# A change to a kernel

A Trainium2 kernel in Tile. Each change is traced through the code before it is run; then its result is given, and at the end why.

## The inputs

From the reference program:

~~~python
D_MODEL = 1024
BATCH = 1
SEQ = 512
DEPTH = 2
GRID_W = 64
HEAD_DIM = D_MODEL // 16
Q_BLOCK = 128
RMS_EPS = 1e-6
NEG_INF = -1e30
NA_HEADS = 4
NA_WIN_H = 8
NA_WIN_W = 16
DIFF_HEADS = 4
DIFF_QK_DIM = HEAD_DIM // 2
DIFF_V_DIM = HEAD_DIM
GQA_Q_HEADS = 4
GQA_KV_HEADS = 2
AXIAL_THETA = 10000.0
DIL_HEADS = 4
DIL_PAIRS = ((128, 1), (512, 4), (2048, 16))
ROPE_THETA = 500000.0
ROPE_FRACTION = 4
D_FF = ((8 * D_MODEL // 3 + 255) // 256) * 256
NA_W = NA_HEADS * HEAD_DIM
DIFF_QK_W = DIFF_HEADS * 2 * DIFF_QK_DIM
DIFF_V_W = DIFF_HEADS * DIFF_V_DIM
GQA_Q_W = GQA_Q_HEADS * HEAD_DIM
GQA_KV_W = GQA_KV_HEADS * HEAD_DIM
DIL_W = DIL_HEADS * HEAD_DIM
IN_SIZES = (NA_W, NA_W, NA_W, DIFF_QK_W, DIFF_QK_W, DIFF_V_W, GQA_Q_W, GQA_KV_W, GQA_KV_W, DIL_W, DIL_W, DIL_W)
IN_WIDTH = sum(IN_SIZES)
MIX_WIDTH = NA_W + DIFF_V_W + GQA_Q_W + DIL_W
kernel_name = 'hybrid_parallel_head_encoder'
~~~

The reference program's inputs, by name, type and shape:

~~~text
x: float32 [1, 512, 1024]
ffn1_norm: float32 [2, 1024]
ffn1_w_gate: float32 [2, 1024, 2816]
ffn1_w_up: float32 [2, 1024, 2816]
ffn1_w_down: float32 [2, 2816, 1024]
mix_norm: float32 [2, 1024]
w_in: float32 [2, 1024, 2816]
w_out: float32 [2, 1024, 1024]
na_q_norm: float32 [2, 64]
na_k_norm: float32 [2, 64]
na_rel_bias: float32 [2, 4, 15, 31]
diff_q_norm: float32 [2, 32]
diff_k_norm: float32 [2, 32]
diff_lambda_q1: float32 [2, 32]
diff_lambda_k1: float32 [2, 32]
diff_lambda_q2: float32 [2, 32]
diff_lambda_k2: float32 [2, 32]
diff_out_norm: float32 [2, 64]
gqa_q_norm: float32 [2, 64]
gqa_k_norm: float32 [2, 64]
dil_q_norm: float32 [2, 64]
dil_k_norm: float32 [2, 64]
ffn2_norm: float32 [2, 1024]
ffn2_w_gate: float32 [2, 1024, 2816]
ffn2_w_up: float32 [2, 1024, 2816]
ffn2_w_down: float32 [2, 2816, 1024]
~~~

## The kernel

This version passes the check below.

~~~python
import math
from contextlib import ExitStack
import numpy as np
import concourse.bass as bass
import concourse.tile as tile
from concourse import mybir
from concourse._compat import with_exitstack
F32 = mybir.dt.float32
F32R = mybir.dt.float32r
AF = mybir.ActivationFunctionType
ALU = mybir.AluOpType
AX = mybir.AxisListType
P = 128
D = 1024
S = 512
DEPTH = 2
F = 2816
NDC = D // P
EPS = 1e-6
BIG = 1e30
GRID_W = 64
RAW = 3
PIECES = 6
AHEAD = 4
NA, DF, GQ, DL = range(4)
ORDER = (NA, DF, DL, GQ)
ENDS = (1.0, 0.9, 0.97, 1.0)
WEIGHTS = (2.6, 4.0, 3.5, 3.5)
C_COLS = {}
_at = 0
for _n, _w in (
    ("ident", 128), ("hd", 2),
    ("dlc", 32), ("dls", 32), ("dfc", 16), ("dfs", 16), ("gqc", 128), ("gqs", 128),
    ("nam", 48), ("na0", 32), ("na3", 32), ("dl", 2048),
):
    C_COLS[_n] = (_at, _w)
    _at += _w
C_WIDTH = _at
C_STAY = C_COLS["dl"][0]
def constants():
    f = np.float32
    c = np.zeros((P, C_WIDTH), f)
    def put(name, a):
        at, w = C_COLS[name]
        c[:, at:at + w] = np.asarray(a, f).reshape(P, w)
    p = np.arange(P)
    put("ident", np.eye(P))
    put("hd", (p[:, None] // 64 == np.arange(2)[None, :]) / 64.0)
    pos = (np.arange(4)[:, None] * 16 + (p // 16) * GRID_W + p % 16).reshape(-1)
    delta = (pos[None, :] - pos[:, None]).reshape(4, P, S).transpose(1, 0, 2)
    n = np.zeros(delta.shape)
    for window, dil in ((128, 1), (512, 4), (2048, 16)):
        side = (window // 2) // dil
        n += (delta % dil == 0) & (np.abs(delta) <= side * dil)
    put("dl", np.where(n > 0, -np.log(np.maximum(n, 1.0)), BIG))
    def rope(pos, dim, theta):
        e = np.arange(0, dim, 2, dtype=f) / f(dim)
        inv = (f(1.0) / np.power(f(theta), e)).astype(f)
        ang = (pos.astype(f)[:, None] * inv[None, :]).astype(f)
        tiles = lambda a: a.astype(f).reshape(4, P, dim // 2).transpose(1, 0, 2)
        return tiles(np.cos(ang)), tiles(np.sin(ang))
    for name, dim in (("dl", 16), ("df", 8)):
        cs, sn = rope(pos, dim, 500000.0)
        put(name + "c", cs)
        put(name + "s", sn)
    rows, cols = rope(pos // GRID_W, 32, 10000.0), rope(pos % GRID_W, 32, 10000.0)
    for i, name in enumerate(("gqc", "gqs")):
        put(name, np.stack([rows[i], cols[i]], axis=1))
    for name, blk, first, width in (("nam", 1, 0, 48), ("na0", 0, 0, 32), ("na3", 3, 32, 32)):
        q = 16 * blk + p % 16
        lo = np.clip(q - 8, 0, 48)
        k = first + np.arange(width)
        inside = (k[None, :] >= lo[:, None]) & (k[None, :] < lo[:, None] + 16)
        put(name, np.where(inside, 0.0, BIG))
    return c
V_COLS = {}
_at = 0
for _n, _w in (
    ("na_q_norm", 64), ("na_k_norm", 64), ("diff_q_norm", 32), ("diff_k_norm", 32),
    ("gqa_q_norm", 64), ("gqa_k_norm", 64), ("dil_q_norm", 64), ("dil_k_norm", 64),
    ("diff_lambda_q1", 32), ("diff_lambda_k1", 32), ("diff_lambda_q2", 32), ("diff_lambda_k2", 32),
):
    V_COLS[_n] = (_at, _w)
    _at += _w
V_WIDTH = _at
class Step:
    def __init__(self, cost, go, src=None, aside=False, ahead=AHEAD):
        self.cost, self.go, self.src, self.aside, self.ahead = cost, go, src, aside, ahead
def weave(mains, fills, ends):
    out, at, prev = [], 0, 0
    placed = []
    for main, fill, end in zip(mains, fills, ends):
        upto = at + end * sum(x.cost for x in main)
        total = sum(x.cost for x in fill)
        done = 0
        for x in fill:
            placed.append((prev + (done + x.cost / 2) / total * (upto - prev), x))
            done += x.cost
        prev = upto
        at += sum(x.cost for x in main)
    at = 0
    for x in (x for main in mains for x in main):
        out.append(x)
        at += x.cost
        while placed and placed[0][0] <= at:
            out.append(placed.pop(0)[1])
    return out + [x for _, x in placed]
@with_exitstack
def encoder(ctx: ExitStack, tc: tile.TileContext, a: dict, out: bass.AP):
    nc = tc.nc
    PS = bass.MemoryType.PSUM
    pool = lambda name, bufs=1, **kw: ctx.enter_context(tc.tile_pool(name=name, bufs=bufs, **kw))
    cp = pool("cp")
    xp = pool("xp")
    wp = pool("wp")
    pp = pool("pp", 6)
    tp = pool("tp")
    ps = pool("ps", 1, space=PS)
    def psum(kind):
        return ps.tile([P, 512], F32, tag="ps" + kind, name="ps" + kind, bufs=2)
    pairs = [0]
    def two_banks():
        pairs[0] += 1
        return [psum(k) for k in ("aa", "bb", "cc", "dd")[(pairs[0] - 1) % 4]]
    cst = cp.tile([P, C_STAY], F32, name="cst")
    ident = cst[:, 0:P]
    gcol = cp.tile([P, 3 * DEPTH + 1, NDC], F32, name="gcol")
    ones = cp.tile([P, P], F32, name="ones")
    def C(name):
        at, w = C_COLS[name]
        return cst[:, at:at + w]
    X = [xp.tile([P, S], F32, name=f"X{c}") for c in range(NDC)]
    XH = [xp.tile([P, S], F32R, name=f"XH{c}") for c in range(NDC)]
    XL = [xp.tile([P, S], F32R, name=f"XL{c}") for c in range(NDC)]
    acc = xp.tile([P, S], F32, name="acc")
    def tmp(name, shape=(P, 512), dt=F32):
        return tp.tile(list(shape), dt, tag="t", name=name, bufs=4)
    def tiny(name, n, bufs=4):
        return tp.tile([P, n], F32, tag="y_" + name, name=name, bufs=bufs)
    def split(src, hi, lo, aside=False):
        nc.scalar.copy(hi, src)
        (nc.gpsimd if aside else nc.vector).tensor_tensor(out=lo, in0=src, in1=hi.bitcast(F32), op=ALU.subtract)
    def run(steps):
        pieces = [x.src + (x.aside,) for x in steps if x.src]
        blocks, left = [], {}
        for b, _, _, _ in pieces:
            if id(b) not in left:
                blocks.append(b)
            left[id(b)] = left.get(id(b), 0) + 1
        raws, ready = {}, []
        loaded, held = [0], [0]
        def place(b, tag="raw"):
            raws[id(b)] = wp.tile([P, b.shape[1], b.shape[2]], F32, tag="raw", name="raw", bufs=RAW) if tag == "raw" else \
                tp.tile([P, 4, 256], F32, tag="pt", name="raw0", bufs=4)
            loaded[0] += 1
            held[0] += tag == "raw"
            return raws[id(b)]
        def load():
            while loaded[0] < len(blocks) and held[0] < RAW:
                b = blocks[loaded[0]]
                nc.sync.dma_start(out=place(b), in_=b)
        firsts = [(b, place(b, ("raw", "pt")[i % 2])) for i, b in enumerate(blocks[:4])]
        for c0, c1 in ((0, 1), (1, 2), (2, 4), (4, 6), (6, 8)):
            for c in range(c0, c1):
                nc.sync.dma_start(out=X[c], in_=a["x"][c * P:(c + 1) * P, :])
            for i in range(2):
                b, raw = firsts[2 * (c0 // 4) + i]
                (nc.scalar if c0 == 0 and i == 0 else nc.sync).dma_start(out=raw[:, c0 % 4:c0 % 4 + c1 - c0, :], in_=b[:, c0 % 4:c0 % 4 + c1 - c0, :])
        load()
        used = 0
        for x in steps:
            used += x.src is not None
            while len(ready) < min(len(pieces), used + x.ahead):
                b, k, n, aside = pieces[len(ready)]
                w = raws[id(b)][:, k:k + n, :]
                hi, lo = (wp.tile([P, 2, b.shape[2]], F32R, tag=z, name=z, bufs=PIECES)[:, :n, :] for z in ("hi", "lo"))
                split(w, hi, lo, aside)
                ready.append((hi, lo))
                left[id(b)] -= 1
                if left[id(b)] == 0:
                    held[0] -= all(b is not blocks[i] for i in (1, 3))
                    load()
            if x.src:
                x.go(ready[used - 1])
            else:
                x.go()
    def rows(w, r0, n, c0, m):
        b = w[r0 * P:(r0 + n) * P, c0:c0 + m].rearrange("(c p) f -> p c f", p=P)
        return [(b, k, 2) for k in range(0, n, 2)]
    def mm3(o, lh, ll, rh, rl, start, stop, shared=False):
        nc.tensor.matmul(o, lh, rh, start=start, stop=False, skip_group_check=shared)
        nc.tensor.matmul(o, lh, rl, start=False, stop=False, skip_group_check=shared)
        nc.tensor.matmul(o, ll, rh, start=False, stop=stop, skip_group_check=shared)
    def feed_high(dc, g):
        nc.scalar.activation(out=XH[dc], in_=X[dc], func=AF.Copy, scale=gcol[:, g, dc:dc + 1])
    def feed_low(dc, g):
        gc = gcol[:, g, dc:dc + 1]
        nc.vector.scalar_tensor_tensor(out=XL[dc], in0=X[dc], scalar=gc, in1=XH[dc].bitcast(F32), op0=ALU.mult, op1=ALU.subtract)
    def square(dc):
        if dc == 0:
            nc.scalar.activation(out=acc, in_=X[dc], func=AF.Square)
        else:
            sq = tmp("sq")
            nc.scalar.activation(out=sq, in_=X[dc], func=AF.Square)
            nc.gpsimd.tensor_tensor(out=acc, in0=acc, in1=sq, op=ALU.add)
    def rsqrt_begin(src, n, scale):
        v, y = (tp.tile([P, n], F32, tag=f"rs{k}", name="rs" + k, bufs=3) for k in "vy")
        nc.vector.tensor_scalar(out=v, in0=src, scalar1=scale, scalar2=EPS, op0=ALU.mult, op1=ALU.add)
        nc.scalar.activation(out=y, in_=v, func=AF.Ln)
        nc.scalar.activation(out=y, in_=y, func=AF.Exp, scale=-0.5)
        return v, y
    def rsqrt_end(v, y, s, r=None, wide=None):
        nc.vector.scalar_tensor_tensor(out=s, in0=y, scalar=-0.5, in1=y, op0=ALU.mult, op1=ALU.mult)
        nc.vector.tensor_tensor(out=s, in0=s, in1=v, op=ALU.mult)
        o = y
        if wide is not None:
            nc.vector.tensor_tensor(out=y, in0=y, in1=r, op=ALU.mult)
            o = wide
            s, y = (z.unsqueeze(2).to_broadcast(wide.shape) for z in (s, y))
        nc.vector.scalar_tensor_tensor(out=o, in0=s, scalar=1.5, in1=y, op0=ALU.add, op1=ALU.mult)
        return o
    def rsqrt(src, n, scale):
        v, y = rsqrt_begin(src, n, scale)
        return rsqrt_end(v, y, tp.tile([P, n], F32, tag="rss", name="rss", bufs=2))
    def token_rstd(bank, preload=True):
        if preload:
            nc.scalar.preload_act_table_set("natural_log_exp_and_others")
        vps = psum(bank)
        for t in range(4):
            nc.tensor.matmul(vps[:, t:t + 1], acc[:, t * P:(t + 1) * P], ones[:, 0:1], start=True, stop=True)
        return rsqrt(vps[:, 0:4], 4, 1.0 / D)
    def ffn(l, names, g_next, last, first=False):
        wg, wu, wd = (a[n][l] for n in names)
        st = {}
        steps = []
        def rstd():
            st["y"] = token_rstd("d", not first)
        def spread():
            dg = tmp("dg", (P, 4, P))
            nc.vector.tensor_tensor(
                out=dg, in0=ident.unsqueeze(1).to_broadcast([P, 4, P]),
                in1=st["y"].unsqueeze(2).to_broadcast([P, 4, P]), op=ALU.mult)
            rps = psum("d")
            nc.tensor.matmul(rps, ones, dg.rearrange("p t q -> p (t q)"), start=True, stop=True)
            st["R"] = tp.tile([P, S], F32, tag="rv", name="R", bufs=1)
            nc.scalar.copy(st["R"], rps)
        def up_products(fp, wi, k0, src):
            def go(w):
                hi, lo = w
                if k0 == 0:
                    if (fp, wi) == (0, 0):
                        pairs[0] = 0
                    st[wi] = two_banks()
                for k in range(src[2]):
                    kc = k0 + k
                    for j in range(2):
                        mm3(st[wi][j], hi[:, k, j * P:(j + 1) * P], lo[:, k, j * P:(j + 1) * P],
                            XH[kc], XL[kc], kc == 0, kc == NDC - 1)
                if k0 + src[2] < NDC:
                    return
                if fp == 0:
                    st["late", wi] = lambda banks=st[wi]: finish_up(fp, wi, banks)
                else:
                    finish_up(fp, wi, st[wi])
            return Step(2600, go, src)
        def finish_up(fp, wi, banks):
            for j in range(2):
                if wi == 0:
                    g = st["g", j] = tmp("g")
                    nc.vector.tensor_tensor(out=g, in0=banks[j], in1=st["R"], op=ALU.mult)
                    nc.scalar.activation(out=g, in_=g, func=AF.Silu)
                else:
                    u = tmp("u")
                    nc.vector.tensor_tensor(out=u, in0=banks[j], in1=st["R"], op=ALU.mult)
                    nc.gpsimd.tensor_tensor(out=u, in0=st["g", j], in1=u, op=ALU.mult)
                    st["u", j] = u
            if wi:
                for j in range(2):
                    h = pp.tile([P, S], F32R, tag="ph", name="ph")
                    lo = pp.tile([P, S], F32R, tag="pl", name="pl")
                    split(st["u", j], h, lo)
                    st["p", fp + j] = h, lo
        def down_products(f0, nf, dp, k0, final, src):
            def go(w):
                hi, lo = w
                if final and not last and dp == k0 == 0 and g_next % 3 == 1:
                    pairs[0] = 1
                if k0 == 0:
                    st["d"] = two_banks()
                end = last and final and dp == NDC - 2 and k0 + 2 == nf
                order = [(k, j) for k in range(2) for j in range(2)]
                for k, j in sorted(order, key=lambda kj: kj[1]) if end else order:
                    kc = k0 + k
                    mm3(st["d"][j], hi[:, k, j * P:(j + 1) * P], lo[:, k, j * P:(j + 1) * P],
                        *st["p", f0 + kc], kc == 0, kc == nf - 1)
                if k0 + 2 == nf:
                    for j in range(2):
                        if last and final:
                            r = slice((dp + j) * P, (dp + j + 1) * P)
                            for q in (slice(0, 256), slice(256, 512)) if dp == NDC - 2 else (slice(0, 512),):
                                o = X[dp + j][:, q]
                                nc.vector.scalar_tensor_tensor(
                                    out=o, in0=st["d"][j][:, q], scalar=0.5, in1=o, op0=ALU.mult, op1=ALU.add)
                                (nc.scalar if j else nc.sync).dma_start(out=out[r, q], in_=o)
                            continue
                        nc.vector.scalar_tensor_tensor(
                            out=X[dp + j], in0=st["d"][j], scalar=0.5, in1=X[dp + j], op0=ALU.mult, op1=ALU.add)
                    if final and not last:
                        for j in range(2):
                            feed_high(dp + j, g_next)
                        for j in range(2):
                            feed_low(dp + j, g_next)
                        for j in range(2 if g_next % 3 == 1 else 0):
                            square(dp + j)
            return Step(2600, go, src)
        groups = ((0, 6), (6, 6), (12, 6), (18, 4))
        for gi, (f0, nf) in enumerate(groups):
            for fp in range(f0, f0 + nf, 2):
                for kb in (0, 4):
                    src = [rows((wg, wu)[wi], kb, 4, fp * P, 256) for wi in range(2)]
                    if first and fp == 0:
                        for k, n in ((0, 1), (1, 1), (2, 2)) if kb == 0 else ((0, 2), (2, 2)):
                            steps += [up_products(fp, wi, kb + k, (src[wi][0][0], k, n)) for wi in range(2)]
                    else:
                        steps += [up_products(fp, wi, kb + 2 * i, src[wi][i]) for wi in range(2) for i in range(2)]
            final = gi == len(groups) - 1
            for dp in range(0, NDC, 2):
                src = rows(wd, f0, 4, dp * P, 256) + (rows(wd, f0 + 4, 2, dp * P, 256) if nf == 6 else [])
                steps += [down_products(f0, nf, dp, k0, final, src[k0 // 2]) for k0 in range(0, nf, 2)]
        late = Step(0, lambda: [st["late", wi]() for wi in range(2)])
        if first:
            for x, n in zip(steps, (1, 2, 1, 2, 2, 3, 3)):
                x.ahead = n
            b = [begin(dc) for dc in range(NDC)]
            return (b[:1] + steps[:1] + b[1:2] + steps[1:2] + b[2:4] + steps[2:4] + b[4:6] + steps[4:6] + b[6:] + steps[6:11]
                    + [Step(0, rstd)] + steps[11:12] + [Step(0, spread), late] + steps[12:])
        begun = [y for dc in range(NDC) for y in (steps[dc], Step(0, lambda dc=dc: square(dc)))]
        return begun + steps[8:9] + [Step(0, rstd)] + steps[9:10] + [Step(0, spread), late] + steps[10:]
    def mix(l):
        w_in, w_out = a["w_in"][l], a["w_out"][l]
        lam_init = 0.8 - 0.6 * math.exp(-0.3 * l)
        my = {}
        rt = lambda t: my["r"][:, t:t + 1]
        OUT = [None] * NDC
        G = [{} for _ in range(4)]
        mask = {}
        def V(name):
            at, w = V_COLS[name]
            return my["vec"][:, at:at + w]
        def fetch():
            my["vec"] = tp.tile([P, V_WIDTH], F32, tag="rv", name="vec", bufs=1)
            nc.gpsimd.dma_start(out=my["vec"], in_=a["vectors"][l].unsqueeze(0).to_broadcast([P, V_WIDTH]))
            for h in range(2):
                fetch_bias(h)
        def prepare():
            for n, sc in (("na", -0.125), ("diff", 32 ** -0.5), ("gqa", 0.125), ("dil", -0.125)):
                nc.vector.tensor_scalar(out=V(n + "_q_norm"), in0=V(n + "_q_norm"), scalar1=sc, scalar2=None, op0=ALU.mult)
            lam2 = tiny("lam2", 64, 1)
            at = V_COLS["diff_lambda_q1"][0]
            l4 = my["vec"][:, at:at + 128].rearrange("p (a b d) -> p a b d", a=2, b=2)
            nc.vector.tensor_tensor(out=lam2.rearrange("p (a d) -> p a d", a=2), in0=l4[:, :, 0, :], in1=l4[:, :, 1, :], op=ALU.mult)
            my["ls"] = tiny("ls", 2, 1)
            nc.vector.reduce_sum(out=my["ls"], in_=lam2.rearrange("p (a d) -> p a d", a=2), axis=AX.X)
            my["ogain"] = tiny("ogain", 1, 1)
            nc.vector.tensor_scalar(out=my["ogain"], in0=gcol[:, 3 * DEPTH, l:l + 1], scalar1=1.0 - lam_init, scalar2=None, op0=ALU.mult)
            for h in range(2):
                build_bias(h, ("na0", "na3"))
                build_bias(h, ("nam",))
        def rstd():
            my["r"] = token_rstd("c")
            le = tiny("le", 2, 1)
            nc.scalar.activation(out=le, in_=my["ls"], func=AF.Exp)
            my["nlam"] = tiny("nlam", 1, 1)
            nc.vector.tensor_tensor(out=my["nlam"], in0=le[:, 1:2], in1=le[:, 0:1], op=ALU.subtract)
            nc.vector.tensor_scalar(out=my["nlam"], in0=my["nlam"], scalar1=-lam_init, scalar2=None, op0=ALU.add)
        BIAS = {"na0": (16, 2), "nam": (0, 3), "na3": (0, 2)}
        def fetch_bias(h):
            mask["raw", h] = tp.tile([P, 8, 48], F32, tag="braw", name="braw", bufs=2)
            nc.gpsimd.dma_start(out=mask["raw", h], in_=a["rel_win"][l, h])
        def build_bias(h, names):
            b = tp.tile([P, 512], F32, tag="msk", name="bias", bufs=6)
            at = 0
            for name in names:
                j0, n = BIAS[name]
                for k in range(n):
                    nc.gpsimd.tensor_tensor(
                        out=b[:, at + k * P:at + (k + 1) * P].rearrange("p (r c) -> p r c", c=16),
                        in0=C(name)[:, 16 * k:16 * (k + 1)].unsqueeze(1).to_broadcast([P, 8, 16]),
                        in1=mask["raw", h][:, :, j0 + 16 * k:j0 + 16 * (k + 1)], op=ALU.subtract)
                for t in {"na0": (0,), "nam": (1, 2), "na3": (3,)}[name]:
                    mask[h, t] = b[:, at:at + n * P]
                at += n * P
        def fetch_masks():
            at = C_COLS["dl"][0]
            for t in range(4):
                mask["dl", t] = tp.tile([P, S], F32, tag="msk", name="dl", bufs=6)
                nc.gpsimd.dma_start(out=mask["dl", t], in_=a["consts"][:, at + t * S:at + (t + 1) * S])
        def project(kind, bank):
            st = G[kind]
            d = 32 if kind == DF else 64
            c0 = (0, 768, 1536, 2048)[kind]
            pre = ("na", "diff", "gqa", "dil")[kind]
            nh = 256 // d
            def products(ch, th, part, src):
                def go(w=None):
                    if th == 0 and part == 0:
                        if ch == (1 if kind == GQ else 2):
                            st["vt"] = tp.tile([P, 4, 256], F32, tag="vt", name="vt", bufs=2)
                        if ch < 2:
                            st["x", ch] = tp.tile([P, 4, 256], F32, tag="qk", name="qk", bufs=2)
                            st["ss", ch] = tp.tile([P, 4, nh], F32, tag=f"ss{nh}", name="ss", bufs=2)
                    if w:
                        st["w"] = w
                    if part == 0:
                        st["ac", th] = psum(bank[ch % len(bank)])
                    acs = [st["ac", th][:, 256 * i:256 * (i + 1)] for i in range(2)]
                    hi, lo = st["w"]
                    for k in range(2):
                        kc = 2 * part + k
                        for i in range(2):
                            t = 2 * th + i
                            xh, xl = (x[kc][:, t * P:(t + 1) * P] for x in (XH, XL))
                            mm3(acs[i], xh, xl, hi[:, k], lo[:, k], kc == 0 and i == 0, kc == NDC - 1 and i == 1, True)
                    if part < 3:
                        return
                    if "r" in my:
                        leave(ch, th, acs)
                    else:
                        my["late"] = my.get("late", []) + [lambda: leave(ch, th, acs)]
                return Step(1300, go, src, bank == "a")
            def leave(ch, th, acs):
                put = lambda t, dst, src: nc.scalar.activation(out=dst, in_=src, func=AF.Copy, scale=rt(t))
                for i in range(2):
                    t, o = 2 * th + i, acs[i]
                    if ch == 2:
                        put(t, st["vt"][:, t, :], o)
                    elif kind == GQ and ch == 1:
                        dup = st["x", 1][:, t, :].rearrange("p (h a d) -> p h a d", h=2, a=2)
                        src = o[:, 0:128].rearrange("p (h d) -> p h d", h=2)
                        put(t, dup, src.unsqueeze(2).to_broadcast([P, 2, 2, 64]))
                        put(t, st["vt"][:, t, 0:128], o[:, 128:256])
                    else:
                        put(t, st["x", ch][:, t, :], o)
                if ch < 2:
                    sq = tmp("sq", (P, 2, nh, d))
                    x2 = st["x", ch][:, 2 * th:2 * th + 2, :].rearrange("p t (h d) -> p t h d", d=d)
                    nc.scalar.activation(out=sq, in_=x2, func=AF.Square)
                    nc.vector.reduce_sum(out=st["ss", ch][:, 2 * th:2 * th + 2, :], in_=sq, axis=AX.X)
            def norm_begin(ch):
                def go():
                    st["rs", ch] = rsqrt_begin(st["ss", ch].rearrange("p t h -> p (t h)"), 4 * nh, 1.0 / d)
                return Step(0, go)
            def norm(ch):
                def go():
                    x = st["x", ch]
                    rs = rsqrt_end(*st["rs", ch], tp.tile([P, 4 * nh], F32, tag="rss", name="rss", bufs=2))
                    x4 = x.rearrange("p t (h d) -> p (t h) d", d=d)
                    nc.vector.tensor_tensor(out=x4, in0=x4, in1=rs.unsqueeze(2).to_broadcast([P, 4 * nh, d]), op=ALU.mult)
                    g = V(pre + ("_q_norm", "_k_norm")[ch])
                    nc.gpsimd.tensor_tensor(out=x4, in0=x4, in1=g.unsqueeze(1).to_broadcast([P, 4 * nh, d]), op=ALU.mult)
                    if kind in (DF, DL):
                        cs, sn = (C(("dl" if kind == DL else "df") + z).rearrange("p (t n) -> p t n", t=4) for z in "cs")
                        turn(x, 0, d // 8, cs, sn)
                    elif kind == GQ:
                        for half in range(2):
                            cs, sn = (C("gq" + z).rearrange("p (h t n) -> p h t n", h=2, t=4)[:, half] for z in "cs")
                            turn(x, 32 * half, 16, cs, sn)
                return Step(1000, go)
            def turn(x, first, n, cs, sn):
                v4 = x.rearrange("p t (h d) -> p t h d", d=d)
                x1, x2 = v4[:, :, :, first:first + n], v4[:, :, :, first + n:first + 2 * n]
                cb, sb = (z.unsqueeze(2).to_broadcast([P, 4, nh, n]) for z in (cs, sn))
                m1, m2 = (tp.tile([P, 4, nh, n], F32, tag="m", name=f"m{i}", bufs=2) for i in range(2))
                op = nc.gpsimd.tensor_tensor
                op(out=m1, in0=x1, in1=sb, op=ALU.mult)
                op(out=m2, in0=x2, in1=sb, op=ALU.mult)
                op(out=x1, in0=x1, in1=cb, op=ALU.mult)
                op(out=x2, in0=x2, in1=cb, op=ALU.mult)
                op(out=x1, in0=x1, in1=m2, op=ALU.subtract)
                op(out=x2, in0=x2, in1=m1, op=ALU.add)
            def transpose(ch, c):
                def go():
                    pt = psum("c")
                    for t in range(4):
                        nc.tensor.transpose(pt[:, t * P:(t + 1) * P], st["x", ch][:, t, c * P:(c + 1) * P], ident)
                    hi = tp.tile([P, S], F32R, tag="qkh", name="qkh", bufs=6)
                    lo = tp.tile([P, S], F32R, tag="qkl", name="qkl", bufs=6)
                    split(pt, hi, lo)
                    st["qk"[ch], c] = hi, lo
                return Step(1300, go)
            steps, late = [], []
            for ch in range(2 if kind == GQ else 3):
                src = rows(w_in, 0, 4, c0 + 256 * ch, 256) + rows(w_in, 4, 4, c0 + 256 * ch, 256)
                some = [products(ch, th, part, src[part] if th == 0 else None) for part in range(4) for th in range(2)]
                steps += some[:2] + late + some[2:]
                late = []
                if ch < 2:
                    steps.append(norm_begin(ch))
                    late = [norm(ch)]
            return steps + late, [transpose(ch, c) for c in range(2) for ch in range(2)]
        evacs = [0]
        def copy_out(kind, dst, src):
            evacs[0] += 1
            if kind == DF or evacs[0] % 2:
                nc.scalar.copy(dst, src)
            else:
                nc.vector.tensor_copy(dst, src)
        def low_rows(sc, n, mask, second):
            pr = tp.tile([P, S], F32, tag=("pr", "p1")[second], name="pr", bufs=(4, 2)[second])
            m = tiny("m", 1)
            if mask is None:
                nc.vector.reduce_max(out=m, in_=sc[:, :n], axis=AX.X, negate=True)
                return pr, m, sc[:, :n], 1.0
            nc.vector.tensor_tensor_reduce(
                out=pr[:, :n], in0=sc[:, :n], in1=mask, scale=1.0, scalar=3.0e38, op0=ALU.add, op1=ALU.min, accum_out=m)
            return pr, m, pr[:, :n], -1.0
        def exp_rows(sm, n, pr, m, src, sign):
            nc.scalar.activation(out=pr[:, :n], in_=src, func=AF.Exp, bias=m, scale=sign, accum_out=sm)
            return pr, sm
        def attend(kind):
            st = G[kind]
            span = lambda t: (max(0, t - 1), min(4, t + 2)) if kind == NA else (0, 4)
            pts, probs = {}, {}
            def score(c, t):
                k0, k1 = span(t)
                n = (k1 - k0) * P
                dd, m = (32, 4) if kind == DF else (64, 2)
                def go():
                    use, my["spare"] = ("bbdd", "c") if kind == DF else ("dd", "b") if t % 2 else ("bb", "d")
                    sc = [psum(k) for k in use]
                    for i, (x, y) in enumerate(((0, 0), (0, 1), (1, 0))):
                        for o, r in zip(sc, range(0, P, dd)):
                            nc.tensor.matmul(o[:, :n], st["q", c][x][r:r + dd, t * P:(t + 1) * P], st["k", c][y][r:r + dd, k0 * P:k1 * P],
                                             start=i == 0, stop=i == 2)
                    mk = lambda i: mask[2 * c + i, t] if kind == NA else mask["dl", t] if kind == DL else None
                    low = [low_rows(sc[i], n, mk(i), kind == DF and i % 2) for i in range(m)]
                    if kind == DF:
                        if t == 0:
                            st["s", c] = tp.tile([P, 8], F32, tag="s8", name="s8", bufs=2)
                        sums = [tiny("sm", 1) if i % 2 else st["s", c][:, 2 * t + i // 2:2 * t + i // 2 + 1] for i in range(m)]
                    else:
                        sums = [tiny("sm", 1) for _ in range(m)]
                    got = [exp_rows(x, n, *y) for x, y in zip(sums, low)]
                    if kind == DF:
                        st["got"] = got
                        return
                    rs = [tiny(f"c{i}", 1, 2) for i in range(2)]
                    for r, (_, sm) in zip(rs, got):
                        nc.vector.reciprocal(out=r, in_=sm)
                    for i, (r, (p, _)) in enumerate(zip(rs, got)):
                        nc.vector.tensor_scalar(out=p[:, :n], in0=p[:, :n], scalar1=r, scalar2=None, op0=ALU.mult)
                        probs[c, t, i] = p
                return Step(WEIGHTS[kind] * n, go)
            def mix_maps(c, t):
                def go():
                    got = st.pop("got")
                    for j in range(2):
                        (p0, s0), (p1, s1) = got[2 * j:2 * j + 2]
                        r, q = (tiny(f"c{i}", 1, 2) for i in range(2))
                        nc.vector.reciprocal(out=r, in_=s1)
                        nc.vector.scalar_tensor_tensor(out=q, in0=s0, scalar=my["nlam"], in1=r, op0=ALU.mult, op1=ALU.mult)
                        nc.vector.scalar_tensor_tensor(out=p0, in0=p1, scalar=q, in1=p0, op0=ALU.mult, op1=ALU.add)
                        probs[c, t, j] = p0
                return Step(0, go)
            def turn(c, t, j):
                k0, k1 = span(t)
                n = (k1 - k0) * P
                def go():
                    for i in ((0, 1) if j is None else (j,)):
                        if t % 2 == 0:
                            pts[c, t // 2, i] = tp.tile([P, 4, 256], F32, tag="pt", name="pt", bufs=4)
                        p = probs.pop((c, t, i))
                        tr = psum("c")
                        for k in range(k1 - k0):
                            nc.tensor.transpose(tr[:, k * P:(k + 1) * P], p[:, k * P:(k + 1) * P], ident)
                        q0 = (t % 2) * P
                        copy_out(kind, pts[c, t // 2, i][:, k0:k1, q0:q0 + P], tr[:, :n].rearrange("p (k q) -> p k q", q=P))
                        if kind == NA and c == 0:
                            h = 2 + i
                            if t == 0:
                                fetch_bias(h)
                                if i == 1:
                                    build_bias(2, ("na0", "na3"))
                                    build_bias(3, ("na0", "na3"))
                            elif t == 2:
                                build_bias(h, ("nam",))
                return Step((1 if j is None else 0.5) * 2 * n, go)
            def values(c, half):
                def go():
                    op = psum(my["spare"])
                    blocks = [(k, 0, 256) for k in range(4)]
                    if kind == NA:
                        blocks = [(0, 0, 256), (1, 0, 256), (2, 128, 256)] if half == 0 else [(3, 0, 256), (2, 0, 256), (1, 0, 128)]
                    for i, (k, q0, q1) in enumerate(blocks):
                        for j in range(2):
                            v0 = c * 64 if kind == GQ else (2 * c + j) * 64
                            nc.tensor.matmul(
                                op[j * 64:(j + 1) * 64, q0:q1],
                                st["vt"][:, k, v0:v0 + 64], pts[c, half, j][:, k, q0:q1],
                                start=i == 0, stop=i == len(blocks) - 1, skip_group_check=kind == NA)
                    part = slice(half * 256, half * 256 + 256)
                    if kind != DF:
                        keep(c, op[:, 0:256], part)
                    else:
                        if half == 0:
                            my["sq"], my["o"] = (tp.tile([P, S], F32, tag="df", name=z, bufs=2) for z in ("dfq", "dfo"))
                        nc.scalar.activation(out=my["sq"][:, part], in_=op[:, 0:256], func=AF.Square)
                        nc.scalar.activation(out=my["o"][:, part], in_=op[:, 0:256], func=AF.Copy, scale=my["ogain"])
                return Step(1900, go)
            def keep(c, o, part=slice(0, S)):
                if part.start == 0:
                    if kind == ORDER[3]:
                        OUT[2 * kind + c] = XH[6 + c], XL[6 + c]
                    else:
                        OUT[2 * kind + c] = tuple(pp.tile([P, S], F32R, tag=n, name="o" + n) for n in ("ph", "pl"))
                hi, lo = OUT[2 * kind + c]
                split(o, hi[:, part], lo[:, part])
            def norm_begin(c):
                def go():
                    ms = psum("c")
                    for t in range(4):
                        nc.tensor.matmul(ms[:, 2 * t:2 * t + 2], my["sq"][:, t * P:(t + 1) * P], C("hd"), start=True, stop=True)
                    r, v = (tp.tile([P, 8], F32, tag=f"n{i}", name=f"n{i}", bufs=2) for i in range(2))
                    nc.vector.reciprocal(out=r, in_=st["s", c])
                    nc.vector.tensor_tensor(out=v, in0=ms[:, 0:8], in1=r, op=ALU.mult)
                    nc.vector.tensor_tensor(out=v, in0=v, in1=r, op=ALU.mult)
                    my["rc"], my["vy"] = r, rsqrt_begin(v, 8, 1.0)
                return Step(300, go)
            def norm_end(c):
                def go():
                    o = my["y"] = tp.tile([P, S], F32, tag="df", name="y", bufs=2)
                    rsqrt_end(*my["vy"], tp.tile([P, 8], F32, tag="rss", name="rss", bufs=2), my["rc"], o.rearrange("p (a d) -> p a d", d=64))
                return Step(0, go)
            def norm(c):
                def go():
                    o = my["y"]
                    tr = psum("c")
                    for t in range(4):
                        nc.tensor.transpose(tr[:, t * P:(t + 1) * P], o[:, t * P:(t + 1) * P], ident)
                    nc.vector.tensor_tensor(out=o, in0=tr, in1=my["o"], op=ALU.mult)
                    keep(c, o)
                return Step(500, go)
            def block(c, t):
                turns = [turn(c, t, j) for j in ((0, 1) if kind == DF else (None,))]
                due = [[values(c, t // 2)]] if t % 2 else []
                if t == 3 and kind == DF:
                    due += [[norm_begin(c), norm_end(c)], [norm(c)]]
                return score(c, t), turns, due, [mix_maps(c, t)] if kind == DF else []
            return [(kind, block(c, t)) for c in range(2) for t in range(4)]
        def attention():
            mains = {kind: [] for kind in ORDER}
            turns, due, out = [], [], None
            for kind, (score, *rest) in [x for kind in ORDER for x in attend(kind)]:
                out = mains[kind]
                out.append(score)
                old, due = due, []
                now = old[0] if old else []
                out += now[:1] + turns
                due = old[1:] + (more if turns else [])
                turns, more, end = rest
                out += end + now[1:]
            out += turns[:1] + [x for y in due for x in y] + turns[1:] + [x for y in more for x in y]
            return [mains[kind] for kind in ORDER]
        def out_product(k0, nk, last=False):
            def products(dp, j, k1, src):
                def go(w=None):
                    if w:
                        my["w", k1] = w
                    if last and dp == k1 == j == 0:
                        pairs[0] = 0
                    if last and k1 == 0 and j == 0:
                        my["d"] = two_banks()
                    elif k1 == 0 and not last:
                        my["d"] = [psum("a")] * 2
                    hi, lo = my["w", k1]
                    for k in range(2):
                        mm3(my["d"][j], hi[:, k, j * P:(j + 1) * P], lo[:, k, j * P:(j + 1) * P], *OUT[k0 + k1 + k],
                            k1 + k == 0, k1 + k == nk - 1)
                    if k1 + 2 < nk:
                        return
                    hold = last and dp == NDC - 2
                    some = (j,) if not hold else (0, 1) if j else ()
                    for i in some:
                        nc.vector.tensor_tensor(out=X[dp + i], in0=my["d"][i], in1=X[dp + i], op=ALU.add)
                    if not last:
                        return
                    for i in some:
                        feed_high(dp + i, 3 * l + 2)
                        my.setdefault("low", []).append(dp + i)
                    while len(my["low"]) > (0 if hold and j else 1):
                        feed_low(my["low"].pop(0), 3 * l + 2)
                return Step(1300, go, src, not last)
            steps = []
            for dp in range(0, NDC, 2):
                src = rows(w_out, k0, nk, dp * P, 256)
                steps += [products(dp, j, 2 * i, None if j else src[i]) for j in range(2) for i in range(nk // 2)]
            return steps
        first, turns = project(ORDER[0], "bda")
        steps = first[:8] + first[9:10] + [Step(0, rstd), Step(0, lambda: [f() for f in my["late"]])] + first[8:9] + first[10:]
        mains = attention()
        mains[0] = turns + mains[0]
        mains[1].insert(len(mains[1]) // 2, Step(0, fetch_masks))
        early = out_product(2 * NA, 4)
        fills = [x + y for x, y in (project(kind, "a") for kind in ORDER[1:3])]
        x, y = project(ORDER[3], "a")
        fills.append(x + early[:8] + y)
        fills.append(early[8:] + out_product(2 * DL, 2))
        steps += weave(mains, fills, ENDS)
        steps += out_product(2 * GQ, 2, True)
        return Step(0, fetch), Step(0, prepare), steps
    ctx.enter_context(tc.manual_schedule())
    nc.scalar.preload_act_table_set("natural_log_exp_and_others")
    nc.scalar.dma_start(out=gcol, in_=a["gains"])
    nc.vector.memset(ones, 1.0)
    def begin(dc):
        def go():
            feed_high(dc, 0)
            feed_low(dc, 0)
            if dc == 5:
                nc.gpsimd.dma_start(out=cst, in_=a["consts"][:, 0:C_STAY])
            for c in {0: (), NDC - 1: (NDC - 2, NDC - 1)}.get(dc, (dc - 1,)):
                square(c)
        return Step(0, go, ahead=0)
    steps = []
    for l in range(DEPTH):
        one = ffn(l, ("ffn1_w_gate", "ffn1_w_up", "ffn1_w_down"), 3 * l + 1, False, l == 0)
        fetch, prepare, mixers = mix(l)
        steps += one[:-8] + [fetch] + one[-8:-6] + [prepare] + one[-6:] + mixers
        steps += ffn(l, ("ffn2_w_gate", "ffn2_w_up", "ffn2_w_down"), 3 * l + 3, l == DEPTH - 1)
    run(steps)
_INS = [
    "x", "ffn1_w_gate", "ffn1_w_up", "ffn1_w_down", "w_in", "w_out", "ffn2_w_gate", "ffn2_w_up", "ffn2_w_down",
]
def kernel(**inputs):
    import concourse.bacc as _bacc
    import concourse.tile as _tile
    from concourse import mybir as _mybir
    from concourse.bass_utils import run_bass_kernel_spmd as _run
    nc = _bacc.Bacc("TRN2", target_bir_lowering=False, num_devices=1, dynamic_dma_scratch_size=4096)
    arr = {n: np.asarray(v) for n, v in inputs.items()}
    given = {n: np.ascontiguousarray(arr[n]) for n in _INS}
    cols = [arr[n][l].reshape(NDC, P).T for l in range(DEPTH) for n in ("ffn1_norm", "mix_norm", "ffn2_norm")]
    cols.append(np.concatenate([np.tile(arr["diff_out_norm"][i % DEPTH], 2).reshape(P, 1) for i in range(NDC)], axis=1))
    given["x"] = np.ascontiguousarray(arr["x"][0].reshape(8, 4, 16, D).transpose(3, 1, 0, 2).reshape(D, S))
    given["gains"] = np.ascontiguousarray(np.stack(cols, axis=1))
    given["vectors"] = np.ascontiguousarray(np.concatenate([arr[n] for n in V_COLS], axis=1))
    rel = np.pad(arr["na_rel_bias"], ((0, 0), (0, 0), (0, 0), (16, 16)))
    given["rel_win"] = np.ascontiguousarray(np.stack(
        [rel[:, :, 7 - r:15 - r, 15 - c:63 - c] for r in range(8) for c in range(16)], axis=2))
    given["consts"] = constants()
    arrays, args = {}, {}
    for name, v in given.items():
        arrays[f"in_{name}_dram"] = v
        args[name] = nc.dram_tensor(f"in_{name}_dram", v.shape, _mybir.dt.from_np(v.dtype), kind="ExternalInput").ap()
    out = nc.dram_tensor("out_0_dram", (D, S), F32, kind="ExternalOutput").ap()
    with _tile.TileContext(nc) as tc:
        encoder(tc, args, out)
    r = _run(nc, [arrays], core_ids=[0])
    o = np.asarray(r.results[0]["out_0_dram"]).reshape(D, 4, 8, 16)
    return np.ascontiguousarray(o.transpose(2, 1, 3, 0).reshape(1, S, D))
~~~

## The check

Each version is built for the chip and then run in the instruction-level simulator with its race detector on. The run must end, and the outputs must be finite and agree with the reference within bounds. A version can fail by a data race, a semaphore race, a deadlock, NaN or inf, wrong values, a read of memory that it has not written, or a refusal by the build. The simulator fills memory that was never written with NaN and refuses most reads of bytes that still belong to an earlier tile. Tile gives a tile its slot at its first write; tiles of one tag take their slots in the order in which the code first writes them, while other ready work may be reordered; a deadlock over slots is found when the kernel is built.

## Change 1, to the kernel above

~~~diff
--- before.py
+++ after.py
@@ -25,7 +25,7 @@
 NA, DF, GQ, DL = range(4)
 ORDER = (NA, DF, DL, GQ)
 ENDS = (1.0, 0.9, 0.97, 1.0)
-WEIGHTS = (2.6, 4.0, 3.5, 3.5)
+WEIGHTS = (2.6, 9.0, 3.5, 3.5)
 C_COLS = {}
 _at = 0
 for _n, _w in (
@@ -480,7 +480,7 @@
                 op(out=x2, in0=x2, in1=m1, op=ALU.add)
             def transpose(ch, c):
                 def go():
-                    pt = psum("c")
+                    pt = psum("c" if kind == ORDER[0] else "a")
                     for t in range(4):
                         nc.tensor.transpose(pt[:, t * P:(t + 1) * P], st["x", ch][:, t, c * P:(c + 1) * P], ident)
                     hi = tp.tile([P, S], F32R, tag="qkh", name="qkh", bufs=6)
@@ -606,7 +606,7 @@
                             my["sq"], my["o"] = (tp.tile([P, S], F32, tag="df", name=z, bufs=2) for z in ("dfq", "dfo"))
                         nc.scalar.activation(out=my["sq"][:, part], in_=op[:, 0:256], func=AF.Square)
                         nc.scalar.activation(out=my["o"][:, part], in_=op[:, 0:256], func=AF.Copy, scale=my["ogain"])
-                return Step(1900, go)
+                return Step(700 if kind == DF else 1900, go)
             def keep(c, o, part=slice(0, S)):
                 if part.start == 0:
                     if kind == ORDER[3]:
@@ -649,16 +649,17 @@
             return [(kind, block(c, t)) for c in range(2) for t in range(4)]
         def attention():
             mains = {kind: [] for kind in ORDER}
-            turns, due, out = [], [], None
-            for kind, (score, *rest) in [x for kind in ORDER for x in attend(kind)]:
+            turns, more, due, out = [], [], [], None
+            for kind, (score, own, after, end) in [x for kind in ORDER for x in attend(kind)]:
                 out = mains[kind]
                 out.append(score)
-                old, due = due, []
-                now = old[0] if old else []
-                out += now[:1] + turns
-                due = old[1:] + (more if turns else [])
-                turns, more, end = rest
-                out += end + now[1:]
+                out += (due.pop(0) if due else []) + turns
+                due += more
+                turns, more = own, after
+                if kind == DF:
+                    out += end + turns + [x for y in after[:1] for x in y]
+                    due += after[1:]
+                    turns, more = [], []
             out += turns[:1] + [x for y in due for x in y] + turns[1:] + [x for y in more for x in y]
             return [mains[kind] for kind in ORDER]
         def out_product(k0, nk, last=False):
~~~

### Trace

1. The hunks in order.
 - `WEIGHTS` for DF goes from 4.0 to 9.0. This is a step cost, read only by `weave`.
 - `pt = psum("c" if kind == ORDER[0] else "a")`: the q/k transposes of DF, DL and GQ move from the two `psc` banks to the two `psa` banks. NA keeps `c`.
 - The cost of `values` becomes 700 for DF, again only a weave position.
 - `attention()`: DF blocks now emit mix_maps, both turns and the `values` in the same block. Only the norm groups go to `due`. The order touches tags `pt`, `pr`, `p1`, `df`, `vt` and `psc`.

2. Does the new loop leave non-DF blocks as they were? NA0 emits its score. NA1 emits its score and turn0, with `more` becoming [[values(0,0)]] afterwards. NA2 emits its score and turn1, then `due += more`. NA3 emits its score, values(0,0) and turn2. The old code gives the same sequence, since `old[0]` matches `due.pop(0)`. `block` returns four members, so `(score, own, after, end)` unpacks. `after[:1]` on an empty list at t=0 is empty.

3. NA to DF boundary.
 - NA7 leaves turn7 in `turns` and [[values(1,1)]] in `more`.
 - DF0: score, NA turn7, `due` takes the NA values, then mix_maps(0,0) and two turns.
 - DF1: score, NA values(1,1), mix_maps(0,1), two turns, DF values(0,0).
 - `probs` and `pts` belong to each `attend` call, so keys do not mix. `st.pop("got")` follows its own score every time.
 - NA values takes `my["spare"]`, which is "c" after a DF score. DF scores fill "bbdd", so that bank kind is apart.

4. Do the four `pt` slots suffice? At DF0, NA's (1,0) pair was last read by values(1,0), emitted in NA7. The NA (1,1) pair is still due. DF's (0,0) pair takes the first-named pair's slots, so four are held. DF2's turn(0,2) needs the NA (1,1) slots, whose reader is in DF1. DF4's turn(1,0) needs the (0,0) pair, read in DF1. Each releasing read is emitted before the waiting write, so no cycle forms here.

5. `pr` has four slots and `p1` two. DF0's score takes two `pr` while NA7's two are unturned: four. DF1 takes two more after NA7's and DF0's were turned. The `p1` tiles of DF0 are read last in mix_maps, before DF1's score. Both counts fit, and pressure is lower than with delayed turns.

6. Tag `df` has two slots for three names: `dfq`, `dfo` and `y`. Could values(1,0) overwrite or rebind `my["o"]` before norm(0)?
 - DF1 values(0,0) takes both slots; DF3 values(0,1) fills the other half and queues [[norm_begin, norm_end],[norm]].
 - DF4: score(1,0), norm_begin(0) (last read of `my["sq"]`), norm_end(0), where `y` takes the `dfq` slot.
 - DF5: score(1,1), `due.pop(0)` gives norm(0), which reads `y` and `my["o"]` and then keeps. Only after that come mix_maps, turns and values(1,0).
 - The line `out += (due.pop(0) if due else []) + turns` precedes the DF branch, so both the rebinding and the slot requests come after norm(0).
 - For c=1: DF7 emits values(1,1); DL0 pops norm_begin and norm_end; DL1 pops norm(1). No other `df` user comes in between.

7. End of the DF span: `turns, more` are empty after DF7. DL0 emits its score and the norm group; DL1 its score, norm(1) and DL turn0; DL3 its score and values(0,0). At t=3 the score uses "dd" and spare is "b", so the scores' and values' banks differ. After GQ7 the tail emits turn7 and then [[values(1,1)]]. No step is dropped or doubled.

8. The `a` banks. Projection allocates `st["ac", 0]` and `st["ac", 1]` at part 0 and holds both until `leave` at part 3. A transpose between them would need a third slot, released only by a later instruction. Does one fall there? `project` returns steps and transposes apart, and fills are `x + y`, so transposes come after every `leave`. For GQ the fill is `x + early[:8] + y`. `out_product(0, 4)` makes four steps per dp, so eight steps are two whole dp. Each `psum("a")` of it lives two consecutive steps and its add is emitted before the next. `weave` pops `placed` from the front, so fill order holds across changed costs. No main step uses kind "a": scores use b and d, turns and norms c, values b or c. The `"a"` banks are therefore free of open groups when a transpose takes one.

9. Reads of the transposed bank: `split(pt, hi, lo)` uses ScalarE and VectorE, which the Trainium skill's PSUM page allows; GpSimd, which cannot read PSUM, comes in only with `aside`, and it is not passed here.

10. Weave positions with the new costs. mains[1] is about 8·(4608+1024) + 4·700 + 800 + 512 + 1900 ≈ 51,070.
 - Fill 1 (DL) is 33,200 of projection and norms plus 5,200 of transposes, spread over 0.9 of that. Its transposes lie from about 0.78, after DF score(0,3).
 - `qkh` has six slots: NA holds 1–4, DF c0 takes 5–6, DF c1 1–2, DL c0 3–4 (NA c1, finished), DL c1 5–6 (DF c0, finished). GQ c0 then takes 1–2, free after DF score(1,3). All come in order and before mains[2] begins.
 - `vt` has two slots. DL's is first written near 37,000 of mains[1]; NA's last reader, values(1,1), is at about 12,700. GQ's is written about 13,000 into mains[2], after DF7's values.

11. `early` reads `OUT[0..3]`, including DF's `OUT[3]`, bound in norm(1) at DL1, under 5,000 into mains[2]. Fill 2 starts about 5,100 before mains[2] and spans roughly 34,300. `early` follows 22,800 of 38,400, so at about 15,300 into it. The binding is first by a wide margin. `out_product(2 * DL, 2)` lies in the second half of fill 3, about 15,000 into mains[3], while DL values(1,1) come at GQ1, near 6,500.

12. `fetch_masks` at half of mains[1] stays after all NA scores and before DL's first. The `rs` tags have three slots; a fill's pending pair and the DF norm's make two. `ph`/`pl` hold NA 2, DF 2 and DL 2 of six. Slots and sizes are unchanged, so no space grows.

13. Weighing: arithmetic is untouched; only order and a bank change. The riskiest access is the transpose into the `a` banks beside projection accumulators, closed by `fills = [x + y for x, y in (project(kind, "a") for kind in ORDER[1:3])]` and `fills.append(x + early[:8] + y)`. The next is `df` reuse, closed by the pop before the DF branch. The forecast is a pass.

Verdict before the run: it passes the check (chance of passing: 94 in 100).

### Result

The version passed the check.

## Why change 1 passed

A near version deadlocked:

~~~text
DeadlockException: Deadlock detected!
Tile raw_5126 (needed by I-5127, InstDMACopy from kernel.py::161) is waiting for a slot of tag 'raw' (without tag= or offset=, a tile's tag is its name) of pool 'wp' (bufs=3); all of that tag's slots are held by raw_4584, raw_4767, raw_4909.
Tile dfo_4935 (needed by I-4937, InstActivation from kernel.py::608) is waiting for a slot of tag 'df' of pool 'tp' (bufs=2); all of that tag's slots are held by dfq_4934, y_4877.
Tile psa_4995 (needed by I-4996, InstMatmult from kernel.py::485) is waiting for a slot of tag 'psa' (without tag= or offset=, a tile's tag is its name) of pool 'ps' (bufs=2); all of that tag's slots are held by psa_4719, psa_4986.
[cut]
~~~

From that version to this one:

~~~diff
--- before.py
+++ after.py
@@ -659,5 +659,6 @@
                 if kind == DF:
                     out += end + turns + [x for y in after[:1] for x in y]
-                    turns, more = [], after[1:]
+                    due += after[1:]
+                    turns, more = [], []
             out += turns[:1] + [x for y in due for x in y] + turns[1:] + [x for y in more for x in y]
             return [mains[kind] for kind in ORDER]
~~~

The place most easily broken is the two-slot tag `df`, shared by `dfq`, `dfo` and `y`, together with the name `my["o"]`, which `values(1,0)` rebinds. `norm(0)` must be emitted first, because it reads both `y` and the old `my["o"]`.

Here `due += after[1:]` queues the norm groups at DF3. DF4 pops `norm_begin` and `norm_end`. DF5 pops `norm(0)` in `out += (due.pop(0) if due else []) + turns`, ahead of that block's `values(1,0)`. Both slots are then free in order.

The near version put `after[1:]` in `more`, which reaches `due` only after DF4's pop. DF5 then emitted `norm_end(0)` and `values(1,0)`, and `norm(0)` came at DF6. By then `my["o"]` named the new tile. The message shows `dfo_4935` waiting while `dfq_4934` and `y_4877` hold both slots. `y` is released only after `norm(0)`, whose multiply reads `my["o"]`, now `dfo_4935` itself, so the cycle closes. The `raw` and `psa` waits are likely consequences; the message is cut.

That a tile takes its slot at its first write, and that tiles of one tag are first written in code order, comes from the check's text. That a slot returns only after its tile's last access is how Tile releases a tile, which the check's text does not state. The cycle comes from the code and message.

The moved transposes find `psa` free: they follow each projection's `leave` and whole `early` pairs.

On a chip. No chip run of this version is shown, and a pass in the simulator leaves that open.

The trace in hindsight. The forecast was right. Step 6 decided it: `norm(0)` at DF5 precedes the rebinding of `my["o"]`.

Step 10 is false in "All come in order and before mains[2] begins": GQ's transposes start about 22,800 into mains[2]. It is also false in "about 13,000 into mains[2]" for GQ's `vt`: about 11,600.

Step 11 is false in "spans roughly 34,300": mains[2] costs 28,004, with seven DL turns and three DL values, so the span is about 32,270. "about 15,300 into it" is about 14,050. "about 15,000 into mains[3]" is about 16,100.

None changes an order that the verdict used. The pass settles the doubts over `df`, `pt` and `psa` slots.

To carry over. When queued work is moved between emission lists, place by block number the last reader of each tile and rebound name against the next step that rebinds the name or takes a slot of that tag. A delay of one block can make a reader depend on the very tile that waits for its slot.
